# A change to a kernel

A Trainium2 kernel in raw Bass. Each change is traced through the code before it is run; then its result is given, and at the end why.

## The inputs

From the reference program:

~~~python
D_MODEL = 1024
BATCH = 1
SEQ = 256
DEPTH = 2
POOL_WINDOWS = (2, 4, 8, 16)
POOL_WIDTH = 512
POOL_GROUP = POOL_WIDTH // len(POOL_WINDOWS)
N_HEADS = 8
HEAD_DIM = 64
ATTN_WIDTH = N_HEADS * HEAD_DIM
MOBA_BLOCK = 256
MOBA_TOP_K = 3
Q_CHUNK = 64
ROPE_THETA = 10000.0
N_BRANCH = 2
IN_WIDTH = POOL_WIDTH + 3 * ATTN_WIDTH + N_BRANCH * D_MODEL
D_FF = 2816
EPS = 1e-6
NEG = -1e30
GDN_HEADS = 4
GDN_DK = 128
GDN_DV = 128
GDN_CONV = 4
GDN_CHUNK = 64
RET_HEADS = 4
RET_DK = 64
RET_DV = 128
RET_CHUNK = 64
DIL_HEADS = 4
DIL_DH = 128
DIL_PATTERNS = ((128, 1), (512, 4), (2048, 16))
DIFF_HEADS = 4
DIFF_DK = 64
DIFF_DV = 128
Q_BLOCK = 128
GDN_QK_W = GDN_HEADS * GDN_DK
GDN_V_W = GDN_HEADS * GDN_DV
GDN_CONV_W = 2 * GDN_QK_W + GDN_V_W
RET_QK_W = RET_HEADS * RET_DK
RET_V_W = RET_HEADS * RET_DV
IN0_SPLITS = (GDN_CONV_W, GDN_V_W, GDN_HEADS, GDN_HEADS, RET_QK_W, RET_QK_W, RET_V_W, RET_V_W)
IN0_W = sum(IN0_SPLITS)
MIX0_W = GDN_V_W + RET_V_W
def setup_inputs(seed=0):
    out = dict(first_inputs(seed))
    for name, value in second_inputs(seed + 1).items():
        if name != "x":
            out[name + "_2"] = value
    return out
def setup_inputs(seed=0):
    import zlib
    import numpy as np
    out = dict(_drawn_inputs(seed))
    spreads = {}
    factors = {'q_norm': 3.072,
     'k_norm': 2.902,
     'l0_ffn1_norm_2': 6.898,
     'l0_mix_norm_2': 3.474,
     'l0_gdn_norm_2': 8.0,
     'l0_ffn2_norm_2': 8.0,
     'l1_ffn1_norm_2': 8.0,
     'l1_mix_norm_2': 15.443,
     'l1_lambda_q1_2': 3.592,
     'l1_lambda_k1_2': 7.087,
     'l1_lambda_k2_2': 8.0,
     'l1_diff_norm_2': 200.0,
     'l1_ffn2_norm_2': 31.612,
     'final_norm_2': 24.286}
    for name, (base, spread) in spreads.items():
        noise = np.random.default_rng([zlib.crc32(name.encode()), seed]).standard_normal(out[name].shape)
        drawn = base * np.exp(spread * noise) if base else spread * noise
        out[name] = jnp.asarray(drawn.astype(out[name].dtype))
    for name, factor in factors.items():
        out[name] = (out[name] * factor).astype(out[name].dtype)
    return out
~~~

## The kernel

This version passes the check below. Parts that the changes do not touch are left out, as marked.

~~~python
from contextlib import ExitStack
import math
import concourse.bass as bass
from concourse import mybir
F32 = mybir.dt.float32
F32R = mybir.dt.float32r
ALU = mybir.AluOpType
ACT = mybir.ActivationFunctionType
AX_X = mybir.AxisListType.X
P = 128
SEQ = 256
TT = SEQ // P
D = 1024
KT = D // P
# ... lines 15 to 20 left out
EPS = 1e-6
NEG = -1e30
PIECE = 2048
SLOTS = 3
def starts(program, per_phase):
    out = [0]
    for kind in program:
        out.append(out[-1] + per_phase[kind])
# ... lines 29 to 35 stand in the diff
TURNS = {"ffn": 1, "pool_attn": 2, "delta_ret": 1, "dil_diff": 1}
PRODUCTS = {"ffn": 1, "pool_attn": 3, "delta_ret": 1, "dil_diff": 1}
CHUNKS = {"ffn": 0, "pool_attn": 8, "delta_ret": 4, "dil_diff": 6}
ACT_EVACS = {"ffn": 0, "pool_attn": 8, "delta_ret": 8, "dil_diff": 12}
MAPS = {"ffn": 0, "pool_attn": 8, "delta_ret": 0, "dil_diff": 12}
ROUNDS = {"ffn": 0, "pool_attn": 2, "delta_ret": 0, "dil_diff": 6}
HEAD_NORMS = {"ffn": 0, "pool_attn": 2, "delta_ret": 4, "dil_diff": 4}
# ... lines 43 to 45 left out
def build(nc, program, t):
# ... lines 47 to 51 left out
    evac0 = starts(program, ACT_EVACS)
    map0 = starts(program, MAPS)
    round0 = starts(program, ROUNDS)
    head_norm0 = starts(program, HEAD_NORMS)
# ... lines 56 to 59 left out
    with ExitStack() as ctx:
        def sb(name, shape, dt=F32):
            return ctx.enter_context(nc.sbuf_tensor(name, shape, dt))
        def sem(name):
            return ctx.enter_context(nc.semaphore(name))
        bank = [ctx.enter_context(nc.psum_tensor(f"bank{i}", [P, 512], F32)) for i in range(8)]
        w_raw = [sb(f"w_raw{s}", [P, PIECE]) for s in range(SLOTS)]
# ... lines 67 to 71 left out
        ident = sb("ident", [P, P])
        minus_half = sb("minus_half", [P, 16])
        stat = sb("stat", [P, 3, TT])
        xt_hi = sb("xt_hi", [P, KT, SEQ], F32R)
        xt_lo = sb("xt_lo", [P, KT, SEQ], F32R)
# ... lines 77 to 82 left out
        mix = sb("mix", [P, MIX_FLOATS])
        expsum = sb("expsum", [P, 2, TT, 8])
        negmax = sb("negmax", [P, 2, TT])
        hstat = sb("hstat", [P, 3, 16])
        def carve(sizes):
            parts, at = {}, 0
            for name, size in sizes.items():
                parts[name] = mix[:, at:at + size]
                at += size
            assert at <= MIX_FLOATS, at
            return parts
        landed = [sem(f"weights_landed{s}") for s in range(SLOTS)]
# ... lines 95 to 103 stand in the diff
        gain_in = sem("gain_in")
        x_ready = sem("x_ready")
# ... lines 106 to 117 left out
        dve_step = sem("dve_step")
# ... lines 119 to 121 left out
        act_evac = sem("chunk_tile_taken_by_act")
        gate_added = sem("gate_bias_added")
        hsq_done = sem("head_squares_done")
        hmean_ready = sem("head_mean_ready")
        hrstd_ready = sem("head_rstd_ready")
        diff_done = sem("pool_difference_done")
        diff_ready = sem("pool_difference_ready")
# ... lines 129 to 131 left out
        qk_ready = sem("qk_roped")
# ... lines 133 to 141 left out
        o_ready = sem("attention_round_ready")
        ot_done = sem("attention_transposed")
# ... lines 144 to 150 stand in the diff
            "xt0_ready", "x0_turned", "x0_ready", "level_masked", "t1_done", "t1_ready", "y_done", "x_updated",
            "vb_ready", "kbe_ready", "kd_ready", "u_done", "u_ready", "wt_done", "wt_ready", "rqk_turned", "rqk_ready",
            "rs_done", "rs_ready", "ro_done", "ro_ready", "oa_ready", "sq_ready", "half_normed", "vw_done", "vn_ready",
            "ds_done", "s_ready", "o_done", "gz_ready")}
        ba_hi = sb("ba_hi", [P, KT * 8], F32R)
        ba_lo = sb("ba_lo", [P, KT * 8], F32R)
# ... lines 157 to 162 left out
        half_ready = sem("minus_half_ready")
# ... lines 164 to 185 left out
        def psum3(b, k):
            return bank[b][:, :].rearrange("p (k q) -> p k q", k=k)
# ... lines 188 to 194 stand in the diff
        G = carve(dict(ct_co=4120, k_kd=1024, q_qd_u=1024, v_vb=1024, kb_kbe=1024, gz=1024, rqk_ob=1024, rv=1024,
                       rg=1024, decay_oa=1024, kt_rt=1024, qt_pr=1024, kbt_wt=1024, qdt=1024,
                       ones=128, before=128, after=128, sub=256, below=128, level=768, ret=1024, rope=256,
                       gdn_norm=128, conv=48, alog_dt=8, ba=64, ab=64, gates=64, e4=32, gc=8))
        G_PARAMS = ("ones", "before", "after", "sub", "below", "level", "ret", "rope", "gdn_norm", "conv", "alog_dt", "ba")
# ... lines 200 to 208 left out
        tok = lambda v, d=512: v.rearrange("p (t d) -> p t d", t=TT)
        heads = lambda v, w=64: v.rearrange("p (t h d) -> p t h d", t=TT, d=w)
        def causal_map(g, q_t, k_t, off, width):
            return [(q_t[off:off + width, 0:P], k_t[off:off + width, 0:P]),
# ... lines 213 to 223 stand in the diff
            with sp.Fori(1, rounds) as i:
                for s in range(SLOTS):
                    sp.wait_ge(lo_done, i * SLOTS + (s + 1 - SLOTS))
                    sp.dma_start(w_raw[s][:, :], t["weights"][i * SLOTS + s]).then_inc(landed[s], 16)
            for m in range(rounds * SLOTS, n_pieces):
                s = m % SLOTS
                sp.wait_ge(lo_done, m + 1 - SLOTS)
                sp.dma_start(w_raw[s][:, :], t["weights"][m]).then_inc(landed[s], 16)
            for tt in range(TT):
                sp.wait_ge(xn_ready, TT * normed0[-1] + tt + 1)
                sp.dma_start(t["out"][tt * P:(tt + 1) * P, :], xn[:, tt, :]).then_inc(stored, 16)
            sp.wait_ge(stored, 16 * TT)
        @block.gpsimd
        def _(pool):
            def rstd(k, tt):
                pool.wait_ge(mean_ready, TT * k + tt + 1)
                nc.gpsimd.tensor_tensor(stat[:, 2, tt:tt + 1], stat[:, 1, tt:tt + 1], minus_half[:, 0:1], ALU.pow).then_inc(rstd_ready, 1)
            pool.dma_start(ident[:, :], t["ident"]).then_inc(id_in, 16)
            pool.dma_start(gain[:, :], t["gains"]).then_inc(gain_in, 16)
            pool.memset(minus_half[:, :], -0.5).then_inc(half_ready, 1)
            pool.wait_ge(half_ready, 1)
            def head_rstd(i, n, at=0):
                pool.wait_ge(hmean_ready, i + 1)
                nc.gpsimd.tensor_tensor(hstat[:, 2, at:at + n], hstat[:, 1, at:at + n], minus_half[:, 0:n], ALU.pow).then_inc(hrstd_ready, 1)
            def load_pool_attn(i):
                for name in A_PARAMS:
                    src = t["a_" + name][i] if name in ("pool_w", "pool_scale", "qk_norm") else t["a_" + name]
# ... lines 251 to 256 stand in the diff
                    pool.dma_start(B[name], src.to_broadcast([P, src.shape[1]]) if src.shape[0] == 1 else src).then_inc(params_in, 16)
            def load_delta_ret():
                for name in G_PARAMS:
                    src = t["g_" + name]
                    pool.dma_start(G[name], src.to_broadcast([P, src.shape[1]]) if src.shape[0] == 1 else src).then_inc(params_in, 16)
                for _ in range(2):
# ... lines 263 to 270 stand in the diff
                    else:
                        pool.wait_ge(M["t1_done"], TT * (l - 1))
                    m = G["level"][:, l * P:(l + 1) * P].unsqueeze(1).broadcast_to([P, 8, P])
# ... lines 274 to 289 left out
            for k in range(norms):
# ... lines 291 to 297 left out
                if program[k] == "ffn":
                    load_params(k + 1)
                if program[k] == "pool_attn":
# ... lines 301 to 306 stand in the diff
                    delta_ret(k)
        @block.scalar
        def _(act):
            def split_hi(m, s, skip=False):
                if m == 0:
                    for q in range(4):
                        part = slice(q * 512, (q + 1) * 512)
                        act.wait_ge(first_landed[q], 16)
                        nc.scalar.activation(w_hi[0][:, part], w_raw[0][:, part], ACT.Copy).then_inc(
# ... lines 316 to 320 left out
                nc.scalar.activation(w_hi[s][:, :], w_raw[s][:, :], ACT.Copy).then_inc(hi_done, 1)
            def landed_count(m, s):
# ... lines 323 to 329 stand in the diff
                for j in halves:
                    tt, g = j // 2, j % 2
                    act.wait_ge(xt_done, 4 * turn + j + 1)
                    toks = slice(tt * P, (tt + 1) * P)
                    if norm is None:
                        nc.scalar.activation(xt_hi[:, 4 * g:4 * g + 4, toks], psum3(4 + j, 4), ACT.Copy).then_inc(xt_hi_done, 1)
# ... lines 336 to 341 left out
            def ffn(f, k):
                base = first_piece[k]
                def gates(c):
# ... lines 345 to 418 left out
            def pool_attn(k, i):
                n0, e0, g0 = first_piece[k], evac0[k], map0[k]
# ... lines 421 to 467 left out
            def delta_ret(k):
                n0, e0 = first_piece[k], evac0[k]
                gates, e4 = G["gates"], G["e4"]
# ... lines 471 to 482 left out
                def silu_conv(i):
                    act.wait_ge(M["conv_ready"], i + 1)
                    nc.scalar.activation(co[i % 2], co[i % 2], ACT.Silu).then_inc(M["co_ready"], 1)
                def take_tokens(i, dst):
                    act.wait_ge(M["co_turned"], i + 1)
                    copy_banks(4, dst, "tm_ready")
# ... lines 489 to 498 left out
                for p in range(PIECES["delta_ret"]):
                    ahead(n0 + p)
                    if p == 0:
# ... lines 502 to 504 left out
                        nc.scalar.activation(gates[:, 48:56], gates[:, 40:48], ACT.Exp, scale=-1.0).then_inc(M["exps_ready"], 1)
                        act.wait_ge(M["exps_ready"], 1)
                        nc.scalar.activation(gates[:, 24:32], gates[:, 24:32], ACT.Ln, bias=1.0).then_inc(M["softplus_ready"], 1)
                    if p == 1:
                        act.wait_ge(M["gcum_copied"], 1)
                        nc.scalar.activation(e4, bank[5][:, 0:32], ACT.Exp).then_inc(M["e4_ready"], 1)
                        take_channels(0)
                    if p == 2:
                        act.wait_ge(M["diff_ready"], 1)
                        nc.scalar.activation(G["decay_oa"], G["decay_oa"], ACT.Exp).then_inc(M["decay_ready"], 1)
                    if p == 3:
                        silu_conv(0)
                        take_channels(1)
                        take_tokens(0, G["k_kd"])
                        square(0, G["k_kd"], ("tm_ready", 1))
                    if p == 5:
                        silu_conv(1)
# ... lines 522 to 537 stand in the diff
                        copy_banks(6, G["qdt"], "qdt_ready")
                    if p == 9:
# ... lines 540 to 572 left out
            def dil_diff(k):
                n0, e0, g0, c0 = first_piece[k], evac0[k], map0[k], turned0[k]
# ... lines 575 to 624 left out
            def turned_qk(c, name, b0, bufs=A):
                act.wait_ge(qkt_done, c + 1)
                for b in range(2):
                    ins = nc.scalar.activation(bufs[name][:, b * 512:(b + 1) * 512], bank[b0 + b][:, :], ACT.Copy)
                ins.then_inc(qkt_ready, 1)
            seen = {"pool_attn": 0}
# ... lines 631 to 636 stand in the diff
                    xt_high(0, 0, (2, 3))
                    split_hi(1, 1, True)
# ... lines 639 to 657 left out
        def _(dve):
# ... lines 659 to 701 left out
            def ffn(f, k):
# ... lines 703 to 760 left out
            def delta_ret(k):
                n0, e0, h0 = first_piece[k], evac0[k], head_norm0[k]
                gates = G["gates"]
                per_head = lambda v: v.rearrange("p (n w) -> p n w", w=P)
                th = lambda v: v.unsqueeze(2).broadcast_to([P, 8, P])
                beta, e4, gc = gates[:, 56:64], G["e4"], G["gc"]
                eg, edec = e4[:, 0:8], e4[:, 8:16]
                conv = G["conv"]
                tab = G["rope"].rearrange("p (c t d) -> p c t d", c=2, t=TT)
                ret = G["ret"].rearrange("p (h q) -> p h q", h=4)
                def convolve(i):
                    dve.wait_ge(M["ct_ready"], i + 1)
                    for j in range(3):
                        for c in range(4):
                            w = (4 * i + c) * 4 + j
                            ins = nc.vector.scalar_tensor_tensor(out=co[i % 2][:, c, :], in0=ct[i % 2][:, c, j:j + SEQ],
                                                                 scalar=conv[:, w:w + 1], in1=co[i % 2][:, c, :],
                                                                 op0=ALU.mult, op1=ALU.add)
                        if j < 2:
                            link(ins)
                    ins.then_inc(M["conv_ready"], 1)
                def scaled(out, x, by, ready):
                    nc.vector.tensor_tensor(per_head(out), per_head(x), th(by), ALU.mult).then_inc(M[ready], 1)
# ... lines 784 to 801 left out
                    nc.vector.tensor_tensor(v_new[rows].rearrange("p h e -> p (h e)"), tok(G["q_qd_u"])[rows, tt, :],
                                            bank[4][rows, :], ALU.subtract).then_inc(M["vn_ready"], 1)
                def next_state(n):
# ... lines 805 to 808 left out
                    el = e4[:, 16 + 8 * (n % 2) + 4 * (n // 2):]
                    for h in range(4):
                        ins = nc.vector.scalar_tensor_tensor(out=state[:, h, :], in0=state[:, h, :], scalar=el[:, h:h + 1],
                                                             in1=psum3(5, 4)[:, h, :], op0=ALU.mult, op1=ALU.add)
# ... lines 813 to 825 stand in the diff
                        link(nc.vector.tensor_tensor(g2(0), ba[:, :, 4:8], dt, ALU.add))
                        link(nc.vector.tensor_scalar(gates[:, 8:16], gates[:, 0:8], -1.0, None, ALU.mult))
                        nc.vector.tensor_tensor(gates[:, 16:24], gates[:, 0:8], gates[:, 8:16], ALU.max).then_inc(M["abs_ready"], 1)
                        dve.wait_ge(M["softplus_ready"], 1)
# ... lines 830 to 834 left out
                        nc.vector.reciprocal(beta, gates[:, 48:56]).then_inc(M["g_ready"], 1)
                        nc.vector.tensor_tensor(per_head(G["decay_oa"]), G["before"].unsqueeze(1).broadcast_to([P, 8, P]),
                                                th(gates[:, 0:8]), ALU.mult).then_inc(M["ug_ready"], 1)
                    if p == 1:
                        dve.wait_ge(M["sums_done"], 1)
                        nc.vector.tensor_copy(gc, bank[5][:, 0:8]).then_inc(M["gcum_copied"], 1)
                    if p == 2:
                        dve.wait_ge(M["diff_done"], 1)
                        dve.wait_ge(M["gcum_copied"], 1)
                        for i in range(8):
                            ins = nc.vector.scalar_tensor_tensor(out=per_head(G["decay_oa"])[:, i, :], in0=psum3(6 + i // 4, 4)[:, i % 4, :],
                                                                 scalar=gc[:, i:i + 1], in1=G["below"], op0=ALU.subtract, op1=ALU.add)
                        ins.then_inc(M["diff_ready"], 1)
                        convolve(0)
# ... lines 849 to 868 stand in the diff
                            ins = nc.vector.tensor_tensor(at_m[:, tt].rearrange("p h q -> p (h q)"), bank[6 + tt][:, :],
# ... lines 870 to 873 left out
                        each = lambda v: v.unsqueeze(1).broadcast_to([P, 8, P])
                        dve.wait_ge(M["conv_ready"], 3)
                        dve.wait_ge(M["co_turned"], 3)
# ... lines 877 to 892 stand in the diff
                        rope(heads(G["rqk_ob"]), heads(G["rg"]), tab[:, 0], tab[:, 1], 64).then_inc(qk_ready, 1)
# ... lines 894 to 899 left out
                    if p == 13:
# ... lines 901 to 905 left out
                        dve.wait_ge(act_evac, e0 + 8)
                        nc.vector.tensor_tensor(G["rqk_ob"], G["rqk_ob"], G["rg"], ALU.mult).then_inc(M["half_normed"], 1)
# ... lines 908 to 920 left out
            def dil_diff(k):
                n0, e0, g0, r0, rp = first_piece[k], evac0[k], map0[k], round0[k], rope0[k]
                tab = B["rope"].rearrange("p (c t d) -> p c t d", c=2, t=TT)
                tab_wide = B["rope_wide"].rearrange("p (c t d) -> p c t d", c=2, t=TT)
# ... lines 925 to 927 left out
                def rotate(name, j, tables, w):
                    dve.wait_ge(act_evac, e0 + 2 * j + 2)
                    rope(heads(B[name], w), heads(B["rot"], w), tables[:, 0], tables[:, 1], w).then_inc(qk_ready, 1)
# ... lines 931 to 952 left out
                def head_mean_square(h):
                    dve.wait_ge(hsq_done, head_norm0[k] + h + 1)
                    nc.vector.tensor_scalar(hstat[:, 1, 2 * h:2 * h + 2], hstat[:, 0, 2 * h:2 * h + 2], 1.0 / P, EPS,
                                            ALU.mult, ALU.add).then_inc(hmean_ready, 1)
                def norm_head(h):
                    dve.wait_ge(hrstd_ready, head_norm0[k] + h + 1)
                    for tt in range(TT):
                        ins = nc.vector.scalar_tensor_tensor(out=xn[:, tt, 512 + h * P:512 + (h + 1) * P], in0=d4[:, tt, h],
                                                             scalar=hstat[:, 2, 2 * h + tt:2 * h + tt + 1], in1=B["diff_norm"],
                                                             op0=ALU.mult, op1=ALU.mult)
                    ins.then_inc(diff_normed, 1)
                last = PIECES["dil_diff"] - 1
                for p in range(last + 1):
                    if p == 13:
                        take_round(r0 + 4, g0 + 9, 0, 2, x4[:, :, 0])
                    if p == 14:
# ... lines 969 to 980 stand in the diff
                        if step < 8:
                            soft(g0 + step, 0.125, B["mask"])
                        if step in (4, 6, 8, 10):
# ... lines 984 to 991 stand in the diff
                        norm_head(3)
# ... lines 993 to 1004 left out
            def rope_gains(k, i):
                dve.wait_ge(params_in, params_at(k))
                tab = A["rope"].rearrange("p (c t d) -> p c t d", c=2, t=TT)
# ... lines 1008 to 1014 left out
            def head_norm(c, sq, n, w, scale, eps, x3):
                head_mean(c, sq, n, w, scale, eps)
                head_scale(c, n, w, x3)
            def head_mean(c, sq, n, w, scale, eps):
                dve.wait_ge(hsq_done, c + 1)
                link(nc.vector.tensor_reduce(hstat[:, 0, 0:n], sq.rearrange("p (n w) -> p n w", w=w), AX_X, ALU.add))
                nc.vector.tensor_scalar(hstat[:, 1, 0:n], hstat[:, 0, 0:n], scale, eps, ALU.mult, ALU.add).then_inc(hmean_ready, 1)
            def head_scale(c, n, w, x3):
                dve.wait_ge(hrstd_ready, c + 1)
                link(nc.vector.tensor_tensor(x3, x3, hstat[:, 2, 0:n].unsqueeze(2).broadcast_to([P, n, w]), ALU.mult))
# ... lines 1025 to 1062 left out
            def pool_attn(k, i):
                n0, g0, r0, c0, o0 = first_piece[k], map0[k], round0[k], head_norm0[k], out0[k]
                rg = A["rope_g"].rearrange("p (w c t d) -> p w c t d", w=2, c=2, t=TT)
                gates = tok(A["gates"])
# ... lines 1067 to 1069 left out
                def rotate(which, name):
                    head_scale(c0 + which, 16, 64, A[name].rearrange("p (n w) -> p n w", w=64))
                    rope(heads(A[name]), heads(A["rot"]), rg[:, which, 0], rg[:, which, 1], 64).then_inc(qk_ready, 1)
# ... lines 1073 to 1153 left out
        def _(pe):
            def three(out, a_hi, a_lo, b_hi, b_lo, start, stop):
                nc.tensor.matmul(out, a_hi, b_hi, start=start, stop=False)
                nc.tensor.matmul(out, a_hi, b_lo, start=False, stop=False)
                return nc.tensor.matmul(out, a_lo, b_hi, start=False, stop=stop)
# ... lines 1159 to 1164 left out
            def turn_x(k, halves):
                for j in halves:
                    if not late[k]:
                        pe.wait_ge(xn_ready, TT * normed0[k] + j // 2 + 1)
# ... lines 1169 to 1175 stand in the diff
                    turn_x(k, (j - 1,))
            def turn_first(k):
# ... lines 1178 to 1181 left out
            def turn_rest(k):
                if k == 0:
                    turn_x(k, (2, 3))
                elif late[k]:
                    turn_x(k, (3,))
            def ffn(f, k, n0):
                base = n0
                def up(c, hook=None):
                    for half in range(2):
                        s = (base + half + (0 if isinstance(c, int) and c == 0 else 2)) % SLOTS
                        m = (base + half) if isinstance(c, int) and c == 0 else c * SLOTS + (base + 2 - SLOTS + half)
                        opening = isinstance(c, int) and c == 0
                        if not isinstance(m, int) or m:
                            pe.wait_ge(lo_done, m + 1)
                        for tt in range(TT):
                            if half == 0 and not (isinstance(c, int) and c <= 1):
                                pe.wait_ge(hid_ready, c * TT + (TT * NCH * f + tt + 1 - TT))
                            if isinstance(c, int) and c == 0:
                                pe.wait_ge(xt_lo_done, 4 * turn0[k] + 2 * tt + half + 1)
                            for q in range(4):
                                if isinstance(m, int) and m == 0 and tt == 0:
                                    pe.wait_ge(lo_done if q == 3 else first_lo, 1 if q == 3 else q + 1)
                                kt = 4 * half + q
# ... lines 1205 to 1214 stand in the diff
                            hook()
                def down(c, m, s, hook=None):
# ... lines 1217 to 1305 left out
            def turn_heads(src, b0):
                for c in range(4):
                    for tt in range(TT):
                        at = (c % 2) * SEQ + tt * P
                        ins = nc.tensor.transpose(bank[b0 + c // 2][:, at:at + P], src[:, tt, c * P:(c + 1) * P], ident[:, :])
                return ins
# ... lines 1312 to 1341 left out
            def pool_attn(k, i):
                n0, e0, g0, r0 = first_piece[k], evac0[k], map0[k], round0[k]
# ... lines 1344 to 1424 left out
            def delta_ret(k):
                n0, e0 = first_piece[k], evac0[k]
# ... lines 1427 to 1431 left out
                def channels_piece(i, half):
# ... lines 1433 to 1435 left out
                    for c in range(4):
                        out = psum3(b0 + c // 2, 2)[:, c % 2, :]
                        for q in range(4):
                            kt_ = 4 * half + q
                            cols = slice(q * 512 + c * P, q * 512 + (c + 1) * P)
                            args = dict(skip_group_check=True)
# ... lines 1442 to 1447 stand in the diff
                    for tt in range(TT):
                        for c in range(4):
                            ins = nc.tensor.transpose(bank[4 + tt][:, c * P:(c + 1) * P], co[i % 2][:, c, tt * P:(tt + 1) * P], ident[:, :])
                    ins.then_inc(M["co_turned"], 1)
# ... lines 1452 to 1504 left out
                def own_values(n):
# ... lines 1506 to 1512 left out
                        ins.then_inc(M["ds_done"], 1)
# ... lines 1514 to 1537 stand in the diff
                    if p == 8 and tt == 0:
                        pe.wait_ge(M["tm_ready"], 3)
                        per_tile(4, tile(kt), tile(qt), "qk_done")
                    if p == 8 and tt == 1:
                        pe.wait_ge(M["at_ready"], 1)
                        pe.wait_ge(M["qd_ready"], 1)
                        turn_heads(tok(G["q_qd_u"]), 6).then_inc(M["qdt_turned"], 1)
# ... lines 1545 to 1577 left out
                for p in range(14):
# ... lines 1579 to 1590 left out
                    if p == 0:
                        pe.wait_ge(M["g_ready"], 1)
# ... lines 1593 to 1596 left out
                        ins.then_inc(M["sums_done"], 1)
                    if p == 1:
                        pe.wait_ge(M["ug_ready"], 1)
# ... lines 1600 to 1602 left out
                    if p == 3:
                        pe.wait_ge(M["e4_ready"], 1)
                        turn_channels(0)
# ... lines 1606 to 1614 stand in the diff
                for h in range(4):
                    pr, cols = retention_probs(h), slice(h * P, (h + 1) * P)
# ... lines 1617 to 1621 left out
                pe.wait_ge(M["vb_ready"], 1)
                pe.wait_ge(M["kbe_ready"], 1)
# ... lines 1624 to 1634 left out
                def ready(i, tt):
# ... lines 1636 to 1651 left out
            def dil_diff(k):
                n0, e0, g0, r0, c0, rp = first_piece[k], evac0[k], map0[k], round0[k], turned0[k], rope0[k]
                mapped = lambda name: B[name].rearrange("p (c q) -> p c q", c=4)
                dv, cv = tok(B["dv"]), tok(B["cv"])
# ... lines 1656 to 1663 left out
                def with_tile(p, tt):
# ... lines 1665 to 1672 left out
                        diff_values(step - 3)
                    if (p, tt) == (11, 0):
# ... lines 1675 to 1681 stand in the diff
                        turn_pair(xn, 6, 7)
                        pe.wait_ge(qkt_ready, c0 + 4)
                        dil_scores(0)
                        dil_scores(1)
                for p in range(12):
                    j = p // 2
                    if p % 2 == 0 and j >= 2:
                        pe.wait_ge(act_evac, e0 + 2 * (j - 2) + 2)
                    if p == 5:
                        pe.wait_ge(qk_ready, rp + 2)
                        turn_heads(tok(B["dk"]), 6).then_inc(qkt_done, 1)
                    chunk_piece(k, n0 + p, j, p % 2, lambda tt, p=p: with_tile(p, tt))
                    if p == 3:
                        pe.wait_ge(qk_ready, rp + 1)
# ... lines 1696 to 1702 stand in the diff
                def in_heads(i, q):
                    hi, lo = (first_half, second_half, beside, first_half)[i]
                    return hi[:, q], lo[:, q]
                def ready(i, tt):
# ... lines 1707 to 1775 left out
def rope_table(width):
    import numpy as np
    half = width // 2
# ... lines 1779 to 1781 left out
    tab = np.stack([np.concatenate([cos, cos], 1), np.concatenate([-sin, sin], 1)])
# ... lines 1783 to 1843 left out
    weights = np.concatenate([m for phase in phases for m in phase])
# ... lines 1845 to 1868 left out
~~~

## The check

Each version is built for the chip and then run in the instruction-level simulator with its race detector on. The run must end, and the outputs must be finite and agree with the reference within bounds. A version can fail by a data race, a semaphore race, a deadlock, NaN or inf, wrong values, a read of memory that it has not written, or a refusal by the build. The simulator fills memory that was never written with NaN and refuses most reads of bytes that still belong to an earlier tile.

## Change 1, to the kernel above

~~~diff
--- before.py
+++ after.py
@@ -29,7 +29,7 @@
     return out
 NORMED = {"ffn": 0, "pool_attn": 0, "delta_ret": 1, "dil_diff": 0}
 N_PARAMS = {"ffn": 0, "pool_attn": 8, "delta_ret": 14, "dil_diff": 6}
-ROPES = {"ffn": 0, "pool_attn": 2, "delta_ret": 1, "dil_diff": 4}
+ROPES = {"ffn": 0, "pool_attn": 2, "delta_ret": 1, "dil_diff": 3}
 QK_TURNS = {"ffn": 0, "pool_attn": 2, "delta_ret": 0, "dil_diff": 4}
 O_TURNS = {"ffn": 0, "pool_attn": 1, "delta_ret": 2, "dil_diff": 4}
 BT_SPLITS = {"ffn": 0, "pool_attn": 3, "delta_ret": 2, "dil_diff": 4}
@@ -95,9 +95,12 @@
         hi_done = sem("hi_done")
         lo_done = sem("lo_done")
         used = sem("piece_used")
-        x_in = [sem(f"x_in{tt}") for tt in range(TT)]
+        x_in = [sem(f"x_in{i}") for i in range(3)]
         first_landed = [sem(f"first_piece_landed{q}") for q in range(4)]
         first_hi = sem("first_piece_hi")
+        table_loaded = sem("act_table_loaded")
+        cq_steps = sem("cq_rotation_steps")
+        cq_ready = sem("cq_rotated")
         first_lo = sem("first_piece_lo")
         merged_ready = sem("branches_merged")
         id_in = sem("ident_in")
@@ -144,7 +147,7 @@
         gates_ready = sem("gates_ready")
         branch_ready = sem("branch_gated")
         M = {name: sem("m_" + name) for name in (
-            "ba_hi", "ba_split", "ba_done", "abs_ready", "exps_ready", "softplus_ready", "g_ready", "ug_ready", "sums_done",
+            "ba_hi", "ba_split", "ba_t_done", "ba_t_copied", "ba_done", "abs_ready", "exps_ready", "softplus_ready", "g_ready", "ug_ready", "sums_done",
             "gcum_copied", "e4_ready", "diff_done", "diff_ready", "decay_ready", "pads_zero", "ct_ready", "conv_ready",
             "co_ready", "co_turned", "tm_ready", "normed", "kb_ready", "kt_turned", "kt_ready", "kbt_turned", "kbt_ready",
             "qt_turned", "qt_ready", "qd_ready", "qdt_turned", "qdt_ready", "at_done", "at_ready", "qk_done", "qk_masked",
@@ -188,7 +191,7 @@
         A = carve(dict(probs=768, probs_t=768, u=1024, q=1024, k=1024, v=1024, sq=1024, rot=1024, qt=1024,
                        kt=1024, gates=4096, pool_w=512, pool_scale=4, qk_norm=128, pool_mean=1536,
                        mask=384, rope=256, rope_g=512))
-        B = carve(dict(probs=768, probs_t=768, cq=1024, ck=1024, cv=1024, dq=1024, dk=1024, dv=1024, rot=1024,
+        B = carve(dict(probs=768, probs_t=768, cq=1024, ck=1024, cv=1024, dq=1024, dk=1024, dv=1024, rot=1024, rot_q=1024,
                        cqt=1024, ckt=1024, dqt=1024, dkt=1024, diff=1024, sq=1024, prod=256,
                        mask=384, mask_dil=384, rope=256, rope_wide=512, lambdas=256, diff_norm=128, lam=8))
         B_PARAMS = ("mask", "mask_dil", "rope", "rope_wide", "lambdas", "diff_norm")
@@ -213,11 +216,11 @@
                     (q_t[off:off + width, P:SEQ], k_t[off:off + width, 0:SEQ])]
         @block.sync
         def _(sp):
-            sp.dma_start(x[:, 0, :], t["x"][0:P, :]).then_inc(x_in[0], 16)
-            for q in range(4):
-                sp.dma_start(w_raw[0][:, q * 512:(q + 1) * 512], t["weights"][0][:, q * 512:(q + 1) * 512]).then_inc(first_landed[q], 16)
-            for tt in range(1, TT):
-                sp.dma_start(x[:, tt, :], t["x"][tt * P:(tt + 1) * P, :]).then_inc(x_in[tt], 16)
+            for h in range(2):
+                sp.dma_start(x[:, 0, h * 512:(h + 1) * 512], t["x"][0:P, h * 512:(h + 1) * 512]).then_inc(x_in[h], 16)
+                for q in (2 * h, 2 * h + 1):
+                    sp.dma_start(w_raw[0][:, q * 512:(q + 1) * 512], t["weights"][0][:, q * 512:(q + 1) * 512]).then_inc(first_landed[q], 16)
+            sp.dma_start(x[:, 1, :], t["x"][P:SEQ, :]).then_inc(x_in[2], 16)
             for s in range(1, SLOTS):
                 sp.dma_start(w_raw[s][:, :], t["weights"][s]).then_inc(landed[s], 16)
             rounds = n_pieces // SLOTS
@@ -251,6 +254,17 @@
                     pool.dma_start(A[name], src.to_broadcast([P, 128]) if name == "qk_norm" else src).then_inc(params_in, 16)
                 for tt in range(TT):
                     pool.dma_start(tok(A["gates"])[:, tt, :], t["a_b_gate"][i].to_broadcast([P, 2048])).then_inc(params_in, 16)
+            def rotate_cq(k):
+                pool.wait_ge(act_evac, evac0[k] + 8)
+                q, rot = heads(B["cq"], P), heads(B["rot_q"], P)
+                tab = B["rope_wide"].rearrange("p (c t d) -> p c t d", c=2, t=TT)
+                b = lambda v: v.unsqueeze(2).broadcast_to([P, TT, 4, v.shape[2]])
+                nc.gpsimd.tensor_tensor(rot[:, :, :, 0:64], q[:, :, :, 64:P], b(tab[:, 1, :, 0:64]), ALU.mult)
+                nc.gpsimd.tensor_tensor(rot[:, :, :, 64:P], q[:, :, :, 0:64], b(tab[:, 1, :, 64:P]), ALU.mult).then_inc(cq_steps, 1)
+                pool.wait_ge(cq_steps, 1)
+                nc.gpsimd.tensor_tensor(q, q, b(tab[:, 0]), ALU.mult).then_inc(cq_steps, 1)
+                pool.wait_ge(cq_steps, 2)
+                nc.gpsimd.tensor_tensor(q, q, rot, ALU.add).then_inc(cq_ready, 1)
             def load_dil_diff():
                 for name in B_PARAMS:
                     src = t["b_" + name]
@@ -263,8 +277,22 @@
                     pool.dma_start(ct[_][:, :, 0:3], t["g_zeros"].rearrange("p (c q) -> p c q", c=4)).then_inc(params_in, 16)
             def delta_ret(k):
                 h0 = head_norm0[k]
+                per_head = lambda v: v.rearrange("p (n w) -> p n w", w=P)
+                def scaled(name, by, ready):
+                    v = per_head(G[name])
+                    nc.gpsimd.tensor_tensor(v, v, by.unsqueeze(2).broadcast_to([P, 8, P]), ALU.mult).then_inc(M[ready], 1)
                 head_rstd(h0, 8)
                 head_rstd(h0 + 1, 8)
+                pool.wait_ge(M["kbt_turned"], 1)
+                pool.wait_ge(M["e4_ready"], 1)
+                scaled("kb_kbe", G["e4"][:, 0:8], "kbe_ready")
+                pool.wait_ge(M["kt_turned"], 1)
+                scaled("k_kd", G["e4"][:, 8:16], "kd_ready")
+                pool.wait_ge(M["tm_ready"], 3)
+                scaled("v_vb", G["gates"][:, 56:64], "vb_ready")
+                pool.wait_ge(act_evac, evac0[k] + 2)
+                gz = per_head(G["gz"])
+                nc.gpsimd.tensor_tensor(gz, gz, G["gdn_norm"].unsqueeze(1).broadcast_to([P, 8, P]), ALU.mult).then_inc(M["gz_ready"], 1)
                 for l in range(1, 6):
                     if l == 1:
                         pool.wait_ge(M["x0_ready"], 1)
@@ -301,6 +329,7 @@
                     head_rstd(head_norm0[k], 16)
                     head_rstd(head_norm0[k] + 1, 16)
                 if program[k] == "dil_diff":
+                    rotate_cq(k)
                     for h in range(4):
                         head_rstd(head_norm0[k] + h, 2, 2 * h)
                 if program[k] == "delta_ret":
@@ -323,7 +352,9 @@
                 return 16 * (m // SLOTS + (1 if s else 0))
             def squares(k):
                 for tt in range(TT):
-                    act.wait_ge(x_ready, 4 * (k - 1) + 2 * tt + 2) if k else act.wait_ge(x_in[tt], 16)
+                    if k == 0:
+                        act.wait_ge(x_in[tt], 16)
+                    act.wait_ge(x_ready, 4 * (k - 1) + 2 * tt + 2) if k else act.wait_ge(x_in[1 + tt], 16)
                     nc.scalar.activation(xn[:, tt, :], x[:, tt, :], ACT.Square,
                                          accum_out=stat[:, 0, tt:tt + 1]).then_inc(ss_done, 1)
             def xt_high(turn, norm=None, halves=range(4)):
@@ -522,16 +553,16 @@
                         take_channels(2)
                         take_tokens(1, G["q_qd_u"])
                         square(1, G["q_qd_u"], ("tm_ready", 2))
+                    if p == 6:
                         act.wait_ge(M["kt_turned"], 1)
                         copy_banks(6, G["kt_rt"], "kt_ready")
-                    if p == 6:
+                        silu_conv(2)
                         act.wait_ge(M["kbt_turned"], 1)
                         copy_banks(4, G["kbt_wt"], "kbt_ready")
+                    if p == 7:
+                        take_tokens(2, G["v_vb"])
                         act.wait_ge(M["qt_turned"], 1)
                         copy_banks(6, G["qt_pr"], "qt_ready")
-                        silu_conv(2)
-                    if p == 7:
-                        take_tokens(2, G["v_vb"])
                         take(k, 3, e0, tok(G["gz"]), ACT.Silu, 3)
                     if p == 8:
                         act.wait_ge(M["qdt_turned"], 1)
@@ -631,6 +662,8 @@
             f = 0
             for k, kind in enumerate(program):
                 if k == 0:
+                    act.wait_ge(half_ready, 1)
+                    nc.scalar.activation(hstat[:, 0, :], minus_half[:, :], ACT.Copy).then_inc(table_loaded, 1)
                     act.wait_ge(gain_in, 16)
                     xt_high(0, 0, (0, 1))
                     split_hi(0, 0, True)
@@ -813,13 +846,20 @@
                     ins.then_inc(M["s_ready"], 1)
                 dve.wait_ge(M["ba_hi"], 1)
                 nc.vector.tensor_tensor(ba_lo[:, :], G["ba"], ba_hi[:, :].bitcast(F32), ALU.subtract).then_inc(M["ba_split"], 1)
+                dve.wait_ge(M["ba_t_done"], 1)
+                nc.vector.tensor_copy(G["kt_rt"][0:8, 0:SEQ], bank[4][0:8, 0:SEQ]).then_inc(M["ba_t_copied"], 1)
                 last = PIECES["delta_ret"] - 1
                 for p in range(PIECES["delta_ret"]):
+                    if p == 4:
+                        convolve(1)
+                    if p == 6:
+                        convolve(2)
+                        head_mean(h0 + 1, G["rg"], 8, P, float(P), P * EPS)
                     if p != last:
                         ahead(n0 + p)
                     if p == 0:
                         dve.wait_ge(M["ba_done"], 1)
-                        ba = bank[4][:, 0:16].rearrange("p (t c) -> p t c", t=TT)
+                        ba = bank[5][:, 256:272].rearrange("p (t c) -> p t c", t=TT)
                         g2 = lambda a: gates[:, a:a + 8].rearrange("p (t h) -> p t h", t=TT)
                         dt = G["alog_dt"][:, 4:8].unsqueeze(1).broadcast_to([P, TT, 4])
                         nc.vector.tensor_copy(g2(40), ba[:, :, 0:4])
@@ -849,20 +889,13 @@
                     if p == 4:
                         head_norm(h0, G["rg"], 8, P, 1.0, EPS, per_head(G["k_kd"]))
                         scaled(G["kb_kbe"], G["k_kd"], beta, "kb_ready")
-                        convolve(1)
                     if p == 6:
-                        head_norm(h0 + 1, G["rg"], 8, P, float(P), P * EPS, per_head(G["q_qd_u"]))
+                        head_scale(h0 + 1, 8, P, per_head(G["q_qd_u"]))
                         nc.vector.tensor_copy(hstat[:, 0, 0:1], hstat[:, 1, 0:1]).then_inc(M["normed"], 1)
-                        convolve(2)
-                        dve.wait_ge(M["kbt_turned"], 1)
-                        dve.wait_ge(M["kb_ready"], 1)
+                    if p == 7:
+                        dve.wait_ge(M["qt_turned"], 1)
                         dve.wait_ge(M["e4_ready"], 1)
-                        scaled(G["kb_kbe"], G["kb_kbe"], eg, "kbe_ready")
-                        dve.wait_ge(M["kt_turned"], 1)
-                        scaled(G["k_kd"], G["k_kd"], edec, "kd_ready")
-                        dve.wait_ge(M["qt_turned"], 1)
                         scaled(G["q_qd_u"], G["q_qd_u"], eg, "qd_ready")
-                    if p == 7:
                         dve.wait_ge(M["at_done"], 1)
                         dve.wait_ge(M["decay_ready"], 1)
                         for tt in range(TT):
@@ -877,16 +910,11 @@
                         link(nc.vector.tensor_tensor(flat(inv_t), flat(at_m), each(G["level"][:, 0:P]), ALU.mult))
                         nc.vector.tensor_tensor(flat(inv_t), each(ident[:, :]), flat(inv_t), ALU.subtract).then_inc(M["xt0_ready"], 1)
                     if p == 8:
-                        dve.wait_ge(M["tm_ready"], 3)
-                        scaled(G["v_vb"], G["v_vb"], beta, "vb_ready")
                         dve.wait_ge(M["qk_done"], 1)
                         for tt in range(TT):
                             ins = nc.vector.tensor_tensor(qk_m[:, tt].rearrange("p h q -> p (h q)"), bank[4 + tt][:, :],
                                                           G["decay_oa"][:, tt * 512:(tt + 1) * 512], ALU.mult)
                         ins.then_inc(M["qk_masked"], 1)
-                        dve.wait_ge(act_evac, e0 + 2)
-                        gz = per_head(G["gz"])
-                        nc.vector.tensor_tensor(gz, gz, each(G["gdn_norm"]), ALU.mult).then_inc(M["gz_ready"], 1)
                     if p == 10:
                         update(1)
                         dve.wait_ge(act_evac, e0 + 4)
@@ -969,12 +997,10 @@
                         pair_low(bt0[k] + 3, 5, first_half)
                     if p != last:
                         ahead(n0 + p)
-                    if p == 2:
+                    if p == 1:
                         rotate("dq", 0, tab, 64)
-                    if p == 4:
+                    if p == 3:
                         rotate("dk", 1, tab, 64)
-                    if p == 8:
-                        rotate("cq", 3, tab_wide, P)
                     if p == 10:
                         rotate("ck", 4, tab_wide, P)
                     for step in steps_of(p, 6, 1):
@@ -984,8 +1010,9 @@
                             take_pair((step - 4) // 2)
                         if step in (6, 8, 10):
                             head_mean_square((step - 6) // 2)
-                        if step in (7, 9):
-                            norm_head((step - 7) // 2)
+                        if step == 9:
+                            norm_head(0)
+                            norm_head(1)
                     if p == 10:
                         head_mean_square(3)
                         norm_head(2)
@@ -1169,7 +1196,7 @@
                     elif k:
                         pe.wait_ge(x_ready, 4 * (k - 1) + j + 1)
                     else:
-                        pe.wait_ge(x_in[j // 2], 16)
+                        pe.wait_ge(x_in[min(j, 2)], 16)
                     turn(x if late[k] else xn, j)
             def turn_early(k, j):
                 if late[k] and j in (1, 2):
@@ -1205,10 +1232,10 @@
                                 a = slice(tt * P, (tt + 1) * P)
                                 ins = three(bank[tt if opening else 4 + tt][:, :], xt_hi[:, kt, a], xt_lo[:, kt, a],
                                             up_view(w_hi[s], q), up_view(w_lo[s], q), kt == 0, kt == KT - 1)
+                                if opening and half == 0 and tt == 0 and q == (3 if k else 1):
+                                    turn_rest(k)
                             if half == 1 and tt == 0:
                                 ins.then_inc(up_done, 1)
-                            if opening and half == 0 and tt == 0:
-                                turn_rest(k)
                             if tt == 1:
                                 ins.then_inc(used, 1)
                         if half == 0 and hook:
@@ -1442,6 +1469,8 @@
                             mm(out, w_hi[s][:, cols], xt_hi[:, kt_, :], start=kt_ == 0 and c % 2 == 0, stop=False, **args)
                             mm(out, w_hi[s][:, cols], xt_lo[:, kt_, :], start=False, stop=False, **args)
                             ins = mm(out, w_lo[s][:, cols], xt_hi[:, kt_, :], start=False, stop=kt_ == KT - 1, **args)
+                        if i == 0 and half == 0 and c == 1:
+                            turn_ba()
                     ins.then_inc(used, 1)
                 def turn_channels(i):
                     pe.wait_ge(M["co_ready"], i + 1)
@@ -1514,24 +1543,31 @@
                     read_out(n, "own").then_inc(M["o_done"], 1)
                 pe.wait_ge(M["ba_split"], 1)
                 pe.wait_ge(xt_lo_done, 4 * turn0[k] + 4)
-                for tt in range(TT):
-                    for kt_ in range(KT):
-                        a, c = slice(tt * P, (tt + 1) * P), slice(kt_ * 8, kt_ * 8 + 8)
-                        ins = three(bank[4][:, tt * 8:tt * 8 + 8], xt_hi[:, kt_, a], xt_lo[:, kt_, a], ba_hi[:, c], ba_lo[:, c],
-                                    kt_ == 0, kt_ == KT - 1)
-                ins.then_inc(M["ba_done"], 1)
+                for kt_ in range(KT):
+                    c = slice(kt_ * 8, kt_ * 8 + 8)
+                    ins = three(bank[4][0:8, 0:SEQ], ba_hi[:, c], ba_lo[:, c], xt_hi[:, kt_, :], xt_lo[:, kt_, :],
+                                kt_ == 0, kt_ == KT - 1)
+                ins.then_inc(M["ba_t_done"], 1)
+                def turn_ba():
+                    pe.wait_ge(M["ba_t_copied"], 1)
+                    for tt in range(TT):
+                        ins = nc.tensor.transpose(bank[5][:, 256 + tt * 8:264 + tt * 8], G["kt_rt"][0:8, tt * P:(tt + 1) * P],
+                                                  ident[0:8, 0:8])
+                    ins.then_inc(M["ba_done"], 1)
                 def hook(p, tt):
                     if p == 6 and tt == 0:
+                        pe.wait_ge(M["diff_ready"], 1)
+                        pe.wait_ge(M["kb_ready"], 1)
+                        turn_heads(tok(G["k_kd"]), 6).then_inc(M["kt_turned"], 1)
+                    if p == 6 and tt == 1:
                         pe.wait_ge(M["tm_ready"], 2)
-                        pe.wait_ge(M["kb_ready"], 1)
                         turn_heads(tok(G["kb_kbe"]), 4).then_inc(M["kbt_turned"], 1)
-                    if p == 6 and tt == 1:
+                    if p == 7 and tt == 0:
+                        pe.wait_ge(M["kbt_ready"], 1)
+                        turn_channels(2)
                         pe.wait_ge(M["kt_ready"], 1)
                         pe.wait_ge(M["normed"], 1)
                         turn_heads(tok(G["q_qd_u"]), 6).then_inc(M["qt_turned"], 1)
-                    if p == 7 and tt == 0:
-                        pe.wait_ge(M["kbt_ready"], 1)
-                        turn_channels(2)
                     if p == 7 and tt == 1:
                         pe.wait_ge(M["qt_ready"], 1)
                         per_tile(6, tile(kt), tile(kbt), "at_done")
@@ -1606,9 +1642,6 @@
                     if p == 5:
                         pe.wait_ge(M["tm_ready"], 1)
                         turn_channels(1)
-                        pe.wait_ge(M["diff_ready"], 1)
-                        pe.wait_ge(M["kb_ready"], 1)
-                        turn_heads(tok(G["k_kd"]), 6).then_inc(M["kt_turned"], 1)
                 level_b(5)
                 pe.wait_ge(M["rs_ready"], 4)
                 pe.wait_ge(act_evac, e0 + 6)
@@ -1675,7 +1708,7 @@
                         pe.wait_ge(diff_normed, 2)
                         turn_pair(xn, 4, 6)
                         pe.wait_ge(qkt_ready, c0 + 3)
-                        pe.wait_ge(qk_ready, rp + 4)
+                        pe.wait_ge(qk_ready, rp + 3)
                         turn_heads(tok(B["ck"]), 4).then_inc(qkt_done, 1)
                     if (p, tt) == (11, 1):
                         pe.wait_ge(diff_normed, 4)
@@ -1696,7 +1729,7 @@
                         turn_heads(tok(B["dq"]), 4).then_inc(qkt_done, 1)
                     if p == 10:
                         pe.wait_ge(s_masked, g0 + 8)
-                        pe.wait_ge(qk_ready, rp + 3)
+                        pe.wait_ge(cq_ready, 1)
                         turn_heads(tok(B["cq"]), 4).then_inc(qkt_done, 1)
                 def before(tt):
                     pe.wait_ge(act_evac, e0 + 10 + 2 * tt)
~~~

### Trace

**1. Inventory, in diff order.**
- `ROPES["dil_diff"]` goes 4→3; `x_in` has 3 entries; `table_loaded`, `cq_steps`, `cq_ready`, `ba_t_done` and `ba_t_copied` are new.
- B gains `rot_q=1024`.
- The sync queue loads x tile 0 in two halves.
- Pool gains `rotate_cq` and, in `delta_ret`, the kbe, kd, vb and gz products.
- ACT: `squares` waits change, p 5-7 of `delta_ret` are reordered, and a Copy into `hstat[:,0,:]` is added.
- DVE: ba copy bank 4→`kt_rt`; ba read from bank 5; `convolve(1)`, `convolve(2)` and `head_mean` come before `ahead`; `dq`/`dk` rotate at p 1/3; `norm_head(0)` moves to step 9.
- PE: `x_in[min(j,2)]`, earlier `turn_rest`, transposed ba product with `turn_ba`, moved turns, and waits at rp+3 and `cq_ready`.

**2. Do all readers of x wait for the right half?** `turn` covers tt=j//2, half j%2. j=0 waits `x_in[0]`, j=1 waits `x_in[1]`, and j=2,3 wait `x_in[2]`. `squares(0)` at tt=0 waits 0 and 1; at tt=1 it waits 1 and 2. Each semaphore gets one DMA of 16, so a wait for 16 means that whole DMA landed. The halves are covered.

**3. Table preload.** ACT reads `minus_half` [P,16] after `half_ready` 1, following the Pool memset. It writes `hstat[:,0,:]`. The printed DVE writers, `head_mean` and the `tensor_copy` behind it at p == 6, start after `hsq_done`, which this ACT queue raises later, and ScalarE is strict FIFO. Nothing waits on `table_loaded`, and no stale-value reader is printed.

**4. `turn_rest` inside the q loop.** At k=0 it runs after q=1, before q=2 needs `first_lo` 3. It transposes into banks 6 and 7 while bank 0 holds an open group. The flags are per bank and quadrant, so bank 0 keeps its sum. `ins` in `up` is not reassigned by the call, so `used` still sits on a matmul. For k>0, q=3 is the old place.

**5. Space.** B: 1536+6144+1024+1024+4096+2048+256+768+256+512+256+128+8 = 18056 floats. G: 4120+13312+384+256+128+768+1024+256+128+288 = 20664. G already passes the `MIX_FLOATS` assert, so B fits.

**6. Transposed ba.** lhsT `ba_hi[:, c]` is [128,8] and rhs is [128,256], giving [8,256] in `bank[4][0:8, 0:SEQ]`, 1 KiB of a bank. The three hi/lo terms are the same products. `xt_lo_done` 4·turn0+4 precedes it. DVE waits `ba_t_done` and copies to `kt_rt[0:8, 0:256]`; PE waits `ba_t_copied` and transposes [8,128] with `ident[0:8,0:8]` into [128,8] at bank 5 columns 256-263 and 264-271. DVE reads 256:272 after `ba_done`, matching the layout t·8+c. `ba_t_copied` is raised before DVE's piece loop, so no cycle there.

**7. Does PE wait `g_ready` before `turn_ba`?** That would deadlock, since `g_ready` needs `ba_done`. The p==0 block must follow `channels_piece(0,0)`. The printed loop body ends with the p==5 block and then `level_b(5)`; no piece call follows the p==0 block, so it lies in the omitted lines ahead of it. Thus piece 0, with `turn_ba` after c==1, comes first. Bank 5 is next written after `g_ready`, which follows DVE's ba reads. The line giving `b0` for channels is left out; turns and e4 already use banks 4-7 beside these groups. `turn_ba` has its own local `ins`.

**8. `kt_rt` reuse.** ACT copies banks 6/7 into `kt_rt` after `kt_turned`, which PE raises long after `turn_ba`. Ordered.

**9. Convolutions before `ahead`: a cycle?** `convolve(1)` at DVE p=4 needs `ct_ready` 2, from ACT p=3, from PE piece 3. Its low half was split no later than `ahead(n0+3)`, whether `ahead` prepares one or two pieces ahead. PE's p=3 turn needs `co_ready` 1, which ACT raises before `take_channels(1)`. `convolve(2)` likewise needs piece 5; PE's own turn of `co[1]` needs `co_ready` 2, fed by `convolve(1)`. `head_mean` needs `square(1)`, after `co_turned` 2. All precede DVE p=6 without DVE's further work.

**10. Pieces 6 and 7.** PE at (6,0): `diff_ready`, `kb_ready`, turn k into 6/7. ACT copies it, runs `silu_conv(2)` (`conv_ready` 3 from the start of DVE p=6), then waits `kbt_turned`. PE at (6,1): `tm_ready` 2, turn kb into 4/5. PE at (7,0): `kbt_ready`, `turn_channels(2)` with `co_ready` 3, then `kt_ready`, `normed`, turn q. ACT p=7: `take_tokens(2)`, then `qt_ready`, then `take(3)`. PE at (7,1) needs only `qt_ready`, already ahead of the take. The order matches pairwise, and each bank is evacuated before reuse.

**11. Pool products.** Removed from DVE: waits on `kbt_turned`, `kb_ready` and `kt_turned`; Pool has both turned waits. kb is scaled after `kbt_turned`, which PE raises after `kb_ready`, so DVE's write and PE's read are both ordered. k is scaled after `kt_turned`; DVE's read of k for kb ended at `kb_ready`, before that turn. v waits `tm_ready` 3; beta precedes `kb_ready`. gz waits `act_evac` e0+2, as before. `e4_ready` is waited on. DVE keeps `qt_turned` and `e4_ready` before scaling q. All operands are SBUF fp32, which GpSimd may access. Does holding Pool for gz stall `level_masked`? Its first mask needs `x0_ready`, after DVE p=7's `xt0_ready`, while gz needs only piece 7. No printed wait closes a loop.

**12. `rotate_cq`.** Views are [P,2,4,64] against a table [P,2,64] broadcast over 4. cos is read after cross products: `cq_steps` 1 guards the in-place multiply, 2 guards the add. Is the first, unsignalled product complete by then? Each Q7 core serves its own 16 partitions and moves to the next instruction after finishing its share, so the wait for the second product's increment covers the first product too. `rot_q` is private, so DVE's `rot` is not shared. `rope_wide` landed before DVE's first rotation can read the parameters, and pieces 6/7 need later DVE splits, so `act_evac` +8 carries that order. The exact DVE parameter wait is omitted.

**13. Counts.** DVE raises `qk_ready` for dq, dk, ck: rp+1, rp+2, rp+3. PE waits exactly these; cq uses `cq_ready` 1. The following phases start from `ROPES` 3. dq at p=1 needs pieces 0-1 evacuated and dk at p=3 needs pieces 2-3; their low parts are split by then, and ACT's takes need no later DVE split.

**14. Norm order.** Pool does cq before `head_rstd`; `norm_head(0)` at step 9 waits for it, and `hstat` columns are per head. PE at (11,0) wants `diff_normed` 2, reached at step 9. The `steps_of` body is omitted, but cq's evacuation depends on piece 7 only.

**15. Weighing.** No printed line gives a fault. The riskiest access is the ba transpose through `kt_rt` and bank 5, closed by `pe.wait_ge(M["ba_t_copied"], 1)` and the placement found in step 7. The residual risk sits in omitted bank and step lines. The forecast is a pass.

Verdict before the run: it passes the check (chance of passing: 84 in 100).

### Result

The version failed with a data race.

~~~text
RaceCondition: Single-core race (core 0)
WRITE(mix) without proper synchronization with prior op READ(mix) which is DVE instruction #763, but this WRITE is only synchronized with DVE instructions through #761.
Prior Instruction I-3025 : DVE TensorReduce wait:S[head_squares_done]>=5 out=[dt.float32@hstat_set:[[48, 128], [1, 8]]] in=[dt.float32@mix_set+11288:[[21760, 128], [128, 8], [1, 128]]] op=AluOpType.add axis=AxisListType.X  update:S[dve_step]++1
Current Instruction I-1283 : ACT Activation wait:S[m_tm_ready]>=2 out=[dt.float32@mix_set+11288:[[21760, 128], [1, 1024]]] in=[dt.float32@mix_set+5144:[[21760, 128], [1, 1024]], 0, 1, 0] func=ActivationFunctionType.Square  update:S[head_squares_done]++1
~~~

## Trying a fix

In the message, the ACT `Square` waiting for `m_tm_ready` 2 is `square(1, G["q_qd_u"], ...)`. Offset 5144 is `q_qd_u` (4120+1024). Its output at 11288 is `rg` (4120+7·1024), still being read by DVE #763, the `TensorReduce` waiting for `head_squares_done` 5: `head_norm(h0, G["rg"], ...)`. ACT is ordered only through #761.

ACT raises `tm_ready` itself, so that wait says nothing about DVE. Formerly `convolve(1)` followed `head_norm`, and `silu_conv(1)`'s wait for `conv_ready` 2 covered the reduce. Moving `convolve(1)` ahead removed that order.

The repair must order the second square after the first reduce. `head_mean` raises `hmean_ready` after the linked reduce, so ACT can wait for `head_norm0[k] + 1`; the early convolution stays. `convolve(2)` needs no such wait: no later printed ACT square reuses `rg`.

~~~diff
--- before.py
+++ after.py
@@ -553,4 +553,5 @@
                         take_channels(2)
                         take_tokens(1, G["q_qd_u"])
+                        act.wait_ge(hmean_ready, head_norm0[k] + 1)
                         square(1, G["q_qd_u"], ("tm_ready", 2))
                     if p == 6:
~~~

The count is 5 here, since the reduce waits for `head_squares_done` 5, and it is raised after the reduce of `rg`. That reduce needs `square(0)` from ACT's piece 3, so the new wait should close no cycle. The next `hmean_ready` increment follows the first through Pool's `hrstd_ready`. No space is added. The remaining risk is another order lost by the earlier convolutions or by the Pool products, in left-out lines that the first fault hid. Chance of passing: 77 in 100.

The patched version failed with a data race.

~~~text
RaceCondition: Single-core race (core 0)
WRITE(mix) without proper synchronization with prior op READ(mix) which is DVE instruction #1069, but this WRITE is only synchronized with DVE instructions through #1068.
Prior Instruction I-3452 : DVE TensorTensor wait:S[dve_step]>=60 out=[dt.float32@mix_set+4608:[[21760, 128], [1, 1024]]] in=[dt.float32@mix_set+4608:[[21760, 128], [1, 1024]], dt.float32@mix_set+7680:[[21760, 128], [1, 1024]]] op=AluOpType.add  update:S[qk_roped]++1
Current Instruction I-3458 : DVE TensorTensor wait:S[chunk_tile_taken_by_act]>=28 out=[dt.float32@mix_set+7680:[[21760, 128], [64, 16], [1, 32]]] in=[dt.float32@mix_set+5664:[[21760, 128], [64, 16], [1, 32]], dt.float32@mix_set+17024:[[21760, 128], [64, 2], [0, 8], [1, 32]]] op=AluOpType.mult 
~~~

### A second try, on top of the first

The first fault is gone: the run now stops in `dil_diff`, at a race that the first one hid. In B, offset 4608 is `dq` and 7680 is `rot`. DVE #1069 is the add that ends `rotate("dq", 0, tab, 64)` and reads `rot`; the current `TensorTensor` reads `dk` from 5664 and writes `rot`, opening `rotate("dk", 1, tab, 64)`. Its wait for `act_evac` 28 orders it only through #1068, so the second rotation may overwrite `rot` too early. The change set it off by moving the pair from pieces 2 and 4 to 1 and 3.

The add itself raises `qk_ready`, so DVE waiting for `rp + 1` before `dk` orders the overwrite. `ck` reuses `rot` too, and the change took away the `cq` rotation between; `rp + 2` orders it after `dk`.

~~~diff
--- before.py
+++ after.py
@@ -1002,6 +1002,8 @@
                         rotate("dq", 0, tab, 64)
                     if p == 3:
+                        dve.wait_ge(qk_ready, rp + 1)
                         rotate("dk", 1, tab, 64)
                     if p == 10:
+                        dve.wait_ge(qk_ready, rp + 2)
                         rotate("ck", 4, tab_wide, P)
                     for step in steps_of(p, 6, 1):
~~~

Both waits count increments that earlier instructions of the same DVE queue raise, so they cannot close a cycle with another engine. The later increments stand behind the waits. `dq`, `dk` and `ck` give `rp + 1` to `rp + 3`, and PE's counts stay. No space is added. What remains open is the rest of `dil_diff`: the rotation of `cq` on Pool and the later `norm_head(0)` have left-out neighbours, and either may hide a third fault. Chance of passing: 77 in 100.

The patched version passed the check.

The pass, not run on a chip, confirms the `hmean_ready` wait and the two `qk_ready` waits together; the run between shows the first curing the `rg` race. The `rp + 2` wait is likely spare, since PE waits for `rp + 2` at p == 5 and later `soft` steps need those scores; `soft` is left out. #1068 likely comes from #1069's own `S[dve_step]>=60`, not from `act_evac` 28. What ordered the two rotations before the change is not printed: `ahead` and `rope` are left out.

## Why change 1 failed

The deciding rule is in the Trainium skill's architecture page: engines run in parallel and only semaphores order them. Before the change, `conv_ready` 2 also told ACT that the first reduce was over, which released the squares buffer.

A chip can be harmed there: a late DVE would sum q's squares into k's norm. The intervening PE and ACT work makes this a matter of timing (not run).

The second fault has a rule of its own: the check also wants order, by a wait or an explicit drain, between two DVE instructions that reuse one buffer when either writes it, here `rot`. A wait for another engine's older work does not supply it. A wait for a count raised by the last reader, or by something ordered after it, does, and so does an explicit drain between the two. The same-engine hazard that the Trainium skill's VectorE page measures is a read of a result just written. This one is a write after a read on one in-order queue, with `ahead(n0 + 2)` and `ahead(n0 + 3)` between, so on a chip the `rp + 1` wait may do no more than quiet the check (not run).

The trace in hindsight. Step 9 missed the first fault. It took up `convolve(1)` and asked only "a cycle?", checking that every wait would be met. It never asked what the old order after the first head norm had protected. Step 10 traced the ACT order for pieces 6 and 7 and also left `rg` out.

Step 13 missed the second fault. It checked counts and evacuated pieces for `dq` at p=1 and `dk` at p=3, but not that both rotations write `rot`. Step 12 spoke of `rot` only as not shared with Pool. Step 15's "No printed line gives a fault" was therefore false, and so was its forecast of a pass.

The evidence was printed. DVE names `G["rg"]` as the squares buffer for both printed norms, and ACT has two printed `square` calls, at p 3 and p 5. At p == 5 ACT waits for `conv_ready` 2, then `co_turned` 2, and both now follow from a `convolve(1)` that precedes the reduce. `rotate` passes `B["rot"]` to every `rope` and waits only for `act_evac`. The bodies of `square` and `rope` are left out; that they write `rg` and `rot` is shown by the messages.

The sums in step 5 recount correctly: 18056 and 20664 floats.

To carry over. When a producer block that raises a semaphore moves ahead of a read on the same engine, list the scratch buffers which that semaphore used to release for the waiting engine (here `rg`, reused by the second `square`), and find another wait that covers each. Do the same for scratch that one engine reuses when its blocks move (here `rot`).
